# A change to a kernel

A Trainium2 kernel in raw Bass. Each change is traced through the code before it is run; then its result is given, and at the end why.

## The inputs

From the reference program:

~~~python
D_MODEL = 1024
BATCH = 1
SEQ = 512
DEPTH = 2
CHUNK = 64
Q_BLOCK = 128
N_MIXERS = 2
N_A = (DEPTH + 1) // 2
N_B = DEPTH // 2
MLA_HEADS = 8
MLA_NOPE = 128
MLA_ROPE = 64
MLA_V = 128
MLA_Q_RANK = 384
MLA_KV_RANK = 256
MLA_IN = MLA_Q_RANK + MLA_KV_RANK + MLA_ROPE
ROPE_THETA = 10000.0
DIFF_HEADS = 8
DIFF_HEAD_DIM = 64
DIFF_V = 2 * DIFF_HEAD_DIM
DIFF_IN = 3 * DIFF_HEADS * 2 * DIFF_HEAD_DIM
D_FF = -(-8 * D_MODEL // (3 * 256)) * 256
ALPHA = (2 * DEPTH) ** 0.25
BETA = (8 * DEPTH) ** -0.25
LN_EPS = 1e-5
RMS_EPS = 1e-6
NEG_BIG = -1e30
N_EVEN = (DEPTH + 1) // 2
N_ODD = DEPTH // 2
D_A = D_MODEL // 2
A_CONV = 3
D_B = D_MODEL // 2
POOL_WINDOWS = (2, 4, 8, 16)
POOL_GROUPS = len(POOL_WINDOWS)
POOL_GC = D_B // POOL_GROUPS
EV_IN = 3 * D_A + D_B
EV_MIX = D_A + D_B
D_C = D_MODEL // 2
HEAD_DIM = 64
H_C = D_C // HEAD_DIM
D_D = D_MODEL // 2
D_CONV = 31
OD_IN = 3 * D_C + H_C + 2 * D_D
OD_MIX = D_C + D_D
D_FF_2 = int(math.ceil((8 * D_MODEL / 3) / 256) * 256)
def setup_inputs(seed=0):
    out = dict(first_inputs(seed))
    for name, value in second_inputs(seed + 1).items():
        if name != "x":
            out[name + "_2"] = value
    return out
def setup_inputs(seed=0):
    import zlib
    import numpy as np
    out = dict(_drawn_inputs(seed))
    spreads = {}
    factors = {'mla_g_q': 8.0,
     'mla_g_kv': 8.0,
     'diff_lam_k1': 8.0,
     'diff_lam_q2': 8.0,
     'diff_g_sub': 23.6,
     'od_forget_b_2': 39.016,
     'od_dw_b_2': 8.0,
     'od_cn_g_2': 6.058,
     'od_cn_b_2': 8.0,
     'ev_pool_scale_2': 3.378}
    for name, (base, spread) in spreads.items():
        noise = np.random.default_rng([zlib.crc32(name.encode()), seed]).standard_normal(out[name].shape)
        drawn = base * np.exp(spread * noise) if base else spread * noise
        out[name] = __import__('jax').numpy.asarray(drawn.astype(out[name].dtype))
    for name, factor in factors.items():
        out[name] = (out[name] * factor).astype(out[name].dtype)
    return out
~~~

## The kernel

This version passes the check below. Parts that the changes do not touch are left out, as marked.

~~~python
import itertools
import math
from contextlib import ExitStack
import concourse.bass as bass
import numpy as np
from concourse import mybir
F32 = mybir.dt.float32
F32R = mybir.dt.float32r
ALU = mybir.AluOpType
ACT = mybir.ActivationFunctionType
P = 128
S = 512
NB = S // P
D = 1024
KD = D // P
# ... lines 16 to 21 left out
RING = 6144
HALF = 512
# ... lines 24 to 49 stand in the diff
RCOL = {"cos": 0, "sin": S, "mask": 2 * S}
OUT = (2048,) * 4
# ... lines 52 to 94 left out
        off = PLACED.get((name, i))
# ... lines 96 to 103 left out
    for u, (name, i, size, off, over) in enumerate(UNITS):
# ... lines 105 to 119 left out
    name, i, size, off, over = UNITS[u]
# ... lines 121 to 133 left out
for _u, (_name, _i, _size, _off, _over) in enumerate(UNITS):
# ... lines 135 to 157 left out
    def at(self, d=0):
        return self.n + d
    def add(self, k=1):
        self.n += k
def build(nc, x, xT, par, con, rcon, gb, w, out):
    ctx = ExitStack()
    with ctx:
        def sb(name, shape, dt=F32, stack=ctx):
            return stack.enter_context(nc.sbuf_tensor(name, shape, dt))
        def sem(name):
            return ctx.enter_context(nc.semaphore(name))
        parm = sb("parm", [P, NPAR])
# ... lines 170 to 175 left out
        lam = sb("lam", [P, 8])
# ... lines 177 to 184 left out
        idle = ExitStack()
        CL = sb("CL", [P, 5, S], F32R, idle)
        mVT = [sb(f"mVT{m}", [P, S], F32, idle) for m in range(2)]
        idle.close()
        X = sb("X", [P, NB, D])
        idle = ExitStack()
# ... lines 191 to 196 stand in the diff
        dVS = sb("dVS", [P, NB, S], F32, idle)
        idle.close()
        GB = sb("GB", [P, 2 * D])
        XH = sb("XH", [P, KD, S], F32R)
        XL = sb("XL", [P, KD, S], F32R)
        idle = ExitStack()
# ... lines 203 to 207 left out
        cons = sb("cons", [P, NCON])
# ... lines 209 to 213 left out
        relay = sb("relay", [1, 1])
        sb("pad1", [P, PADDING[1]])
# ... lines 216 to 221 stand in the diff
        idle = ExitStack()
        HH = sb("HH", [P, REST, S], F32R, idle)
        HL = sb("HL", [P, REST, S], F32R, idle)
        idle.close()
# ... lines 226 to 237 left out
        def attention_buffers(ph, tag, maps, y, pt=1):
# ... lines 239 to 245 left out
        ph = ExitStack()
# ... lines 247 to 263 left out
        ph = ExitStack()
# ... lines 265 to 275 left out
        ph = ExitStack()
# ... lines 277 to 281 left out
        idle = ExitStack()
# ... lines 283 to 290 left out
        ph = ExitStack()
        lf_stack = ExitStack()
        lfz, lfa, lfe, lfu, lfl, lfs, lfc, lf0 = (sb(f"lf{n}", [8, S], F32, lf_stack) for n in "zaeulsc0")
        lf_stack.close()
        fL = [[sb(f"fL{i}{m}", [P, S], F32, ph) for m in range(2)] for i in range(2)]
        fPT = [sb("fPT0", [P, NB, S], F32, ph), fPT1]
        idle = ExitStack()
        sgt = sb("sgt", [P, NB, 2 * P], F32, idle)
# ... lines 299 to 325 stand in the diff
        fB = [sq, fB1]
        fBD = [[b[:].rearrange("p (k q) -> p k q", q=P) for b in pair] for pair in ((shift, fBD0), (sqt, fBD1))]
        gate_rows = nc.dram_tensor("gate_rows", (8, S), F32, kind="Internal").ap()
        ph.close()
        bank = [ctx.enter_context(nc.psum_tensor(f"bank{i}", [P, S], F32)) for i in range(8)]
        par_in = sem("par_in")
        x_in = sem("x_in")
# ... lines 333 to 339 left out
        tile_free = sem("tile_free")
# ... lines 341 to 379 left out
        first_lo = sem("first_lo")
        x_split = sem("x_split")
# ... lines 382 to 393 stand in the diff
        rows_kept = sem("rows_kept")
        cn_ready = sem("cn_ready")
# ... lines 396 to 414 left out
        def _(sp):
# ... lines 416 to 421 left out
            sp.dma_start(parm[:], par).then_inc(par_in, 16)
            sp.dma_start(cons[:], con).then_inc(par_in, 16)
# ... lines 424 to 454 left out
        def _(act):
            unit, tiles, srcs, auxf, gates, small = (Count() for _ in range(6))
            def split_w(n=1):
                for _ in range(n):
                    name, i, size, off, overlaps = UNITS[unit.n]
                    arrivals = unit.n // SEMS + (1 if unit.n % SEMS else 0)
                    act.wait_ge(raw_ready[unit.n % SEMS], 16 * arrivals)
                    if overlaps >= 0:
                        act.wait_ge(w_used, overlaps + 1)
                    act.copy(whi[:, off:off + size], raw[:, off:off + size]).then_inc(hi_ready, 1)
                    unit.add()
            def split_block(q):
# ... lines 467 to 469 left out
                if q % 7 in SUMS:
                    act.wait_ge(bsum_ready, sums_to(q))
                    act.copy(whi[:, off:off + size], BS[:]).then_inc(bsum_hi, 1)
                else:
                    act.wait_ge(raw_ready[unit.n % SEMS], 16 * (unit.n // SEMS + (1 if unit.n % SEMS else 0)))
                    act.copy(whi[:, off:off + size], raw[:, off:off + size]).then_inc(bsum_hi, 1)
                unit.add()
            def split_x(dst, src):
                act.wait_ge(src_ready, srcs.at(1))
                act.copy(dst, src).then_inc(act_hi, 1)
                srcs.add()
            def split_at(dst, src, sem_, value):
                act.wait_ge(sem_, value)
                act.copy(dst, src).then_inc(act_hi, 1)
# ... lines 484 to 495 left out
            def split_left(q):
# ... lines 497 to 499 left out
                act.copy(AH[q % 2][:], left(q)).then_inc(asum_hi, 1)
            def ffn(last=False):
# ... lines 502 to 507 left out
                for n in range(2, FFN_UNITS - 1):
# ... lines 509 to 517 left out
                    if n < DOWN_AT and FFN_ORDER[n][0] == "gu":
                        j, i = FFN_ORDER[n][1], gates.n % 2
                        act.wait_ge(tile_done, tiles.at(1))
                        if gates.n >= 2:
                            act.wait_ge(tile_free, tiles.at(-2))
# ... lines 523 to 527 left out
                        if j >= 2 * CHUNK:
                            act.wait_ge(tile_free, tiles.at())
                            act.copy(HH[:, j - 2 * CHUNK, :], sil[i][:]).then_inc(act_hi, 1)
                            lows.add()
                        if j == 2:
                            for e in range(2):
                                earlies.add()
                                act.wait_ge(et_done, earlies.at())
                                act.copy(HF[0][:, e, :], bank[4 + e][:]).then_inc(eh_ready, 1)
# ... lines 537 to 545 left out
            act.activation(lam[:, 4:6], bank[4][:, 0:2], ACT.Exp).then_inc(small_act, 1)
            small.add()
            split_w()
            for j, b, t in LATENT_TILES:
                act.wait_ge(tile_done, t)
                act.activation(CH[:, j, :], bank[b][:], ACT.Copy, scale=pcol("g_c", j)).then_inc(act_hi, 1)
# ... lines 552 to 560 left out
            def exp_row(row, negcol, sumcol, out=None):
                rows_.add()
                act.wait_ge(lg_free, rows_.at())
                act.activation(row if out is None else out, row, ACT.Exp, bias=negcol, scale=-1.0, accum_out=sumcol).then_inc(exp_done, 1)
# ... lines 565 to 567 left out
            def scale_row(row, col):
                act.activation(row, row, ACT.Copy, scale=col).then_inc(p_ready, 1)
                probs.add()
            def keep_p(pt, b, qb):
# ... lines 572 to 574 left out
                act.copy(pt[:, 0:qb + 1, qb * P:n], bank[b][:, 0:n].rearrange("p (k q) -> p k q", q=P)).then_inc(tr_free, 1)
            split_w()
            tiles.add(7)
            def mla_high(p):
                for m in range(2):
                    vax.add()
                    act.wait_ge(va_done, vax.at())
                    act.copy(XH[:, 2 * p + m, :], bank[6 + m][:]).then_inc(oh_ready, 1)
# ... lines 583 to 609 left out
            def distances(h):
                slope = CCOL["slopes"] + h
                act.activation(dB[h % 2][:], dist, ACT.Copy, scale=cons[:, slope:slope + 1]).then_inc(db_ready, 1)
            def high_head(h):
                vax.add()
                act.wait_ge(va_done, vax.at())
                act.activation(YH[:, h, :], bank[7][:], ACT.Copy, scale=gsub[:]).then_inc(oh_ready, 1)
# ... lines 617 to 648 left out
            for t in range(NB):
                act.wait_ge(tile_done, tiles.at(t + 1))
                act.copy(ect[:, t, :], bank[t][:, 0:2 * P]).then_inc(ec_ready, 1)
# ... lines 652 to 661 left out
            for j in range(4):
                split_at(EAH[:, j, :], EY[:, j, :], tile_free, tiles.at(j - 3))
            lows.add(12)
            split_w(3)
# ... lines 666 to 685 stand in the diff
                act.activation(sgt[:, t, :], bank[t][:, 2 * P:4 * P], ACT.Sigmoid).then_inc(gate_done, 1)
# ... lines 687 to 698 stand in the diff
            act.activation(lfa[:], lfz[:], ACT.Abs).then_inc(small_act, 1)
            small.add()
            act.wait_ge(small_act, small.at())
            act.activation(lfs[:], lfa[:], ACT.Sigmoid).then_inc(small_act, 1)
            small.add()
            act.activation(lfe[:], lfa[:], ACT.Exp, scale=-1.0).then_inc(small_act, 1)
            act.wait_ge(small_dve, 2)
            act.activation(lfl[:], lfu[:], ACT.Ln).then_inc(small_act, 1)
# ... lines 707 to 713 stand in the diff
                ins.then_inc(conv_kept, 1)
            def keep_rows(t):
                act.wait_ge(to_rows, t + 1)
                act.copy(fz[t][:, 0:S], bank[3][:]).then_inc(rows_kept, 1)
            def keep_cols(c):
                act.wait_ge(to_cols, c + 1)
                act.copy(fC[:, c, :], bank[3][:]).then_inc(cols_kept, 1)
            def gate_biases(p):
                for m in range(2):
# ... lines 723 to 738 stand in the diff
            def odd_high(k):
                vax.add()
                act.wait_ge(va_done, vax.at())
                act.copy((fYH if k < 2 else XH)[:, k, :], bank[6][:]).then_inc(oh_ready, 1)
            for s in range(17):
                p, qb = divmod(s, 4)
                if s < 16:
# ... lines 746 to 753 left out
                    if qb == 0:
# ... lines 755 to 778 stand in the diff
                if qb == 1 and p < 3 or s in (12, 14):
                    split_w()
                if s == 12:
                    act.wait_ge(tile_free, tiles.at())
# ... lines 783 to 793 left out
        def _(pool):
            unit, his, whis = Count(), Count(), Count()
            def split_w(n=1):
                for _ in range(n):
                    name, i, size, off, overlaps = UNITS[unit.n]
                    pool.wait_ge(hi_ready, whis.at(1))
                    pool.tensor_tensor(wlo[:, off:off + size], raw[:, off:off + size],
                                       whi[:, off:off + size].bitcast(F32), ALU.subtract).then_inc(lo_ready, 1)
                    unit.add()
                    whis.add()
# ... lines 804 to 807 left out
            def split_x(dst, src, hi):
                pool.wait_ge(act_hi, his.at(1))
                pool.tensor_tensor(dst, src, hi.bitcast(F32), ALU.subtract).then_inc(act_lo, 1)
                his.add()
            vars_, norms = Count(), Count()
            def inverse_root():
                vars_.add()
                pool.wait_ge(var_ready, vars_.at())
                pool.tensor_tensor(root[:], st[:, 2 * NB:3 * NB], neg_half[:], ALU.pow).then_inc(root_ready, 1)
# ... lines 817 to 822 left out
            def split_left(q):
                pool.wait_ge(asum_hi, q + 1)
                pool.tensor_tensor(AL[q % 2][:], left(q), AH[q % 2][:].bitcast(F32), ALU.subtract).then_inc(asum_lo, 1)
# ... lines 826 to 889 left out
            layer_norm()
# ... lines 891 to 904 stand in the diff
            split_w()
            inverse_root()
            diagonal_biases(3)
            split_w(2)
            for k in (4, 5, 6, 7):
                split_x(XL[:, k, :], fC[:, k - 4, :], XH[:, k, :])
            split_w()
# ... lines 912 to 916 left out
        def _(pe):
            unit, tiles, los, aux, accs, norms, ins_, roots, probs, lgs, trs, vas = (Count() for _ in range(12))
            freed = {}
            used_up = [0]
            def begin_unit(retire=1):
                plain, q = KINDS[unit.n]
                if plain is not None:
                    pe.wait_ge(lo_ready, plain)
                else:
                    pe.wait_ge(bsum_lo, q + 1)
                off = UNITS[unit.n][3]
                used_up[0] += retire if unit.n else 0
                unit.add()
                return off
# ... lines 931 to 934 left out
            def claim(b):
                if b in freed:
                    pe.wait_ge(*freed[b])
# ... lines 938 to 945 left out
            def tile(b, offs, xh=XH, xl=XL):
                claim(b)
                for k, off in enumerate(offs):
                    ins = product(bank[b][:], off, xh[:, k, :], xl[:, k, :], k == 0, k == len(offs) - 1)
                tile_end(ins, b)
# ... lines 951 to 973 left out
            def unit_into(banks):
                off = begin_unit()
                for t, b in enumerate(banks):
                    tile(b, [off + (k * len(banks) + t) * P for k in range(KD)])
# ... lines 978 to 1018 left out
            def v_transposes(b, src, ready):
                pe.wait_ge(tile_free, ready)
# ... lines 1021 to 1086 left out
            def early_units(b0=4, behind=1):
                def part(t, i, off):
                    rows, out, ks = slice(t * P, (t + 1) * P), bank[b0 + t][:], range(4 * i, 4 * i + 4)
# ... lines 1090 to 1092 left out
                    for k in ks:
                        cols = slice(off + k % 4 * HALF, off + k % 4 * HALF + HALF)
# ... lines 1095 to 1097 left out
                    for k in ks:
                        cols = slice(off + k % 4 * HALF, off + k % 4 * HALF + HALF)
# ... lines 1100 to 1165 left out
            def strassen(q):
                off, i = begin_unit(), q % 2
                pe.wait_ge(asum_lo, q + 1)
                for r in range(2):
                    b, rows = 4 + 2 * i + r, slice(r * P, (r + 1) * P)
                    claim(b)
                    for k in range(4):
                        cols = slice(off + k * HALF, off + (k + 1) * HALF)
# ... lines 1174 to 1233 left out
            pe.matmul(bank[4][:, 0:2], ones[:], lam[:, 0:2], start=True, stop=True).then_inc(small_pe, 1)
# ... lines 1235 to 1246 left out
            pe.wait_ge(tile_free, 2)
# ... lines 1248 to 1251 left out
            for k in range(3):
                pe.wait_ge(tile_free, 4 + k)
# ... lines 1254 to 1264 left out
            for s in range(16):
                p, qb = divmod(s, 4)
                i, n = p % 2, (qb + 1) * P
                if qb == 0:
                    pe.wait_ge(tile_free, tiles.at())
# ... lines 1270 to 1318 left out
            def diff_attend(h):
                pe.wait_ge(tr_free, trs.n)
                claim(7)
                v, cols = (dVS, slice(h * P, (h + 1) * P)) if h < 4 else (dV[h % 2], slice(0, P))
# ... lines 1323 to 1332 left out
            for s in range(32):
                h, j = divmod(s, 4)
                i, n = h % 2, (j + 1) * P
                if j == 0:
                    pe.wait_ge(tile_free, tiles.at(-1 if h in (2, 4, 6) else 0))
# ... lines 1338 to 1389 left out
            pe.wait_ge(tile_free, tiles.at(-1))
# ... lines 1391 to 1407 left out
            unit_into((6, 7))
            def mixed(k):
                return (EPH[:, k, :], EPL[:, k, :]) if k < 4 else (EAH[:, k - 4, :], EAL[:, k - 4, :])
            for ks in OUT_KS:
# ... lines 1412 to 1424 stand in the diff
                for c in range(4):
                    ins = pe.transpose(bank[3][:, c * P:(c + 1) * P], fC[:, c, t * P:(t + 1) * P], ident)
                ins.then_inc(to_rows, 1)
                freed[3] = (rows_kept, t + 1)
            def cols_of(c):
                pe.wait_ge(rows_scaled, NB)
                claim(3)
                for t in range(NB):
                    ins = pe.transpose(bank[3][:, t * P:(t + 1) * P], fz[t][:, c * P:(c + 1) * P], ident)
                ins.then_inc(to_cols, 1)
                freed[3] = (cols_kept, c + 1)
            def odd_attend(p):
                pe.wait_ge(tr_free, trs.n)
                claim(6)
                for kb in range(NB):
                    for m in range(2):
                        half = slice(64 * m, 64 * m + 64)
                        ins = pe.matmul(bank[6][half, kb * P:S], fV[p % 2][:, kb, half], fPT[m][:, kb, kb * P:S],
                                        start=kb == 0, stop=kb == NB - 1)
# ... lines 1444 to 1455 stand in the diff
                if k == 3:
                    pe.wait_ge(tile_free, gated)
# ... lines 1458 to 1470 stand in the diff
                return (fYH[:, k, :], fYL[:, k, :]) if k < 2 else attended(k)
            def odd_out(k):
                place = (ODD_SETS[0] + ODD_SETS[1]).index(k) % 4
                out_k(off, place, *mixed_odd(k), out_ready[k], k == 0, k == 3)
            for s in range(16):
                p, qb = divmod(s, 4)
                i, n = p % 2, (qb + 1) * P
                if qb == 0:
                    pe.wait_ge(tile_free, tiles.at())
# ... lines 1480 to 1489 left out
                if p < 3:
                    pair_steps(off, ODD_SLOTS[2 * qb])
                    if qb == 3:
# ... lines 1493 to 1502 stand in the diff
                    pair_steps(off, ODD_SLOTS[2 * qb + 1])
                if s == 14:
# ... lines 1505 to 1514 stand in the diff
            odd_out(2)
            odd_attend(3)
# ... lines 1517 to 1519 left out
        def _(dve):
# ... lines 1521 to 1526 left out
            def take(op, n=1):
                dve.wait_ge(tile_done, tiles.at(n))
                op().then_inc(tile_free, n)
                tiles.add(n)
# ... lines 1531 to 1559 left out
            def low_half(t, d, banks):
                dve.wait_ge(xh_ready, 8 * norms.n + 2 * t + d + 1)
                cols = slice(t * P, (t + 1) * P)
                dve.tensor_tensor(XL[:, 4 * d:4 * d + 4, cols], bank[banks[(2 * t + d) % 4]][:].rearrange("p (k q) -> p k q", q=P),
                                  XH[:, 4 * d:4 * d + 4, cols].bitcast(F32), ALU.subtract).then_inc(xl_ready, 1)
            def token_norm(b0, tbanks, scale):
# ... lines 1566 to 1569 left out
                for t in range(NB):
# ... lines 1571 to 1579 left out
                    for d in range(2):
                        dve.scalar_tensor_tensor(xhalf(t, d), xhalf(t, d), moment[:, t, 0:1], GB[:, d * HALF:(d + 1) * HALF],
                                                 ALU.subtract, ALU.mult).then_inc(step, 1)
                        steps.add()
                    dve.wait_ge(troot_ready, 4 * norms.n + t + 1)
                    for d in range(2):
                        dve.wait_ge(step, steps.at(d - 1))
                        dve.scalar_tensor_tensor(xhalf(t, d), xhalf(t, d), troot[:, t:t + 1], GB[:, D + d * HALF:D + (d + 1) * HALF],
                                                 ALU.mult, ALU.add).then_inc(xn_ready, 1)
# ... lines 1589 to 1597 left out
            def block_sum(q):
# ... lines 1599 to 1604 left out
                dve.tensor_tensor(BS[:], raw[:, own:own + 2048], raw[:, prev:prev + 2048],
                                  ALU.add if PRODUCTS[q % 7][4] > 0 else ALU.subtract).then_inc(bsum_ready, 1)
            def low_block(q):
# ... lines 1608 to 1610 left out
                dve.tensor_tensor(wlo[:, off:off + 2048], src, whi[:, off:off + 2048].bitcast(F32), ALU.subtract).then_inc(bsum_lo, 1)
            def left_sum(q):
                first, second, sign = PRODUCTS[q % 7][0:3]
                c = q // 7 % 2
                if sign:
                    if q:
                        dve.wait_ge(asum_lo, 7 * ((q - 1) // 7) + max(i for i in LEFT_SUMS if i <= (q - 1) % 7) + 1)
                    dve.wait_ge(tile_free, tiles.at())
                    dve.wait_ge(eh_ready, earlies.at())
                    dve.tensor_tensor(AS[:], corner(c, *first), corner(c, *second),
                                      ALU.add if sign > 0 else ALU.subtract).then_inc(asum_ready, 1)
# ... lines 1622 to 1689 left out
            def normalise(A, i, qb, col):
# ... lines 1691 to 1695 left out
                dve.tensor_scalar(row, row, A["rinv"][:, col:col + 1], None, ALU.mult).then_inc(p_ready, 1)
# ... lines 1697 to 1708 left out
            dve.tensor_tensor(wlo[:, 3072:6144], raw[:, 3072:6144], whi[:, 3072:6144].bitcast(F32),
                              ALU.subtract).then_inc(dve_split, 1)
            dve.wait_ge(par_in, 48)
            dve.tensor_tensor(lam[:, 0:2], parm[:, PCOL["lam"]:PCOL["lam"] + 4:2], parm[:, PCOL["lam"] + 1:PCOL["lam"] + 4:2],
                              ALU.mult).then_inc(small_dve, 1)
            dve.tensor_scalar(gsub[:], pcol("g_sub"), 1.0 - LAMBDA_INIT, None, ALU.mult)
            cosT, sinT, maskT = (rtab[:, RCOL[n]:RCOL[n] + S] for n in ("cos", "sin", "mask"))
            def rope(dst, b):
                dve.wait_ge(tile_done, tiles.at(1))
                for q in range(4):
                    a, o = 32 * q, 32 * (q ^ 1)
                    dve.tensor_tensor(shift[o:o + 32, :], bank[b][a:a + 32, :], sinT[a:a + 32, :], ALU.mult).then_inc(step, 1)
# ... lines 1721 to 1723 left out
                dve.wait_ge(tile_free, tiles.at())
# ... lines 1725 to 1783 left out
            def weights_of_row(s, j):
# ... lines 1785 to 1790 left out
                dve.scalar_tensor_tensor(dL[i][0][:, 0:n], second[:, 0:n], ratio[:, i:i + 1], dL[i][0][:, 0:n],
                                         ALU.mult, ALU.add).then_inc(p_ready, 1)
                link(dve.tensor_scalar(es[:, e:e + 1], rowsum[:, c:c + 1], rowsum[:, c:c + 1], RMS_EPS, ALU.mult, ALU.mult))
            def head_squares(h):
# ... lines 1795 to 1803 left out
                dve.scalar_tensor_tensor(st[:, 2 * NB:3 * NB], tvar[:], 1.0 / P, es[:, e:e + NB], ALU.mult, ALU.add).then_inc(var_ready, 1)
# ... lines 1805 to 1850 left out
            def pool_tile(i):
# ... lines 1852 to 1854 left out
                dve.wait_ge(tile_free, tiles.at())
# ... lines 1856 to 1861 left out
                link(dve.tensor_tensor(EP[:, i, 0:PADW], src[:, PADW:2 * PADW], cons[:, CCOL["invcnt"] + 16 * i:CCOL["invcnt"] + 16 * i + 16], ALU.mult))
                dve.tensor_tensor(EP[:, i, 0:PADW], EP[:, i, 0:PADW], eu[0][:, PADW:2 * PADW], ALU.subtract).then_inc(src_ready, 1)
# ... lines 1864 to 1878 left out
            for i in (2, 3):
                b = (6, 4)[i - 2]
                copy_tile(ec[:], b)
                dve.wait_ge(tile_free, tiles.at())
                take(lambda: dve.tensor_tensor(ez[:, 2:2 + S], bank[b + 1][:], ec[:], ALU.mult))
                dve.wait_ge(tile_free, tiles.at())
                conv_tile(i)
            los.add(4)
            for i in range(4):
                take(lambda: dve.tensor_scalar(EY[:, 4 + i, :], bank[i][:], pcol("pool_s", i), None, ALU.mult))
            for i in range(4):
                take(lambda: dve.tensor_tensor(EY[:, i, :], bank[4 + i][:], EY[:, i, :], ALU.mult))
# ... lines 1891 to 1910 stand in the diff
                        ins = dve.scalar_tensor_tensor(acc, fz[i][:, k:k + S], wk, acc, ALU.mult, ALU.add)
                    if k < TAPS - 1:
# ... lines 1913 to 1931 stand in the diff
            dve.wait_ge(small_dve, 2)
            link(dve.scalar_tensor_tensor(lfc[:], lfu[:], 1.0, lfe[:], ALU.subtract, ALU.subtract))
            link(dve.scalar_tensor_tensor(lfc[:], lfc[:], -1.0 / HD_SCALE, lfs[:], ALU.mult, ALU.mult))
            smalls.add()
            dve.wait_ge(small_act, smalls.at())
# ... lines 1937 to 1946 stand in the diff
                dve.wait_ge(lg_done, lgs.at(1))
# ... lines 1948 to 1954 left out
                dve.tensor_tensor_reduce(
                    out=out[:, n0:n0 + P], in0=bank[b][:, n0:n0 + P], in1=fBD[s // 4 % 2][m][:, qb, :], scale=-HD_SCALE,
                    scalar=first, op0=ALU.add, op1=ALU.min, accum_out=negmax[:, col:col + 1]).then_inc(lg_free, 1)
            def row_stats(t):
                dve.wait_ge(rows_kept, t + 1)
# ... lines 1960 to 1966 stand in the diff
                o, c = (p + 1) % 2, 2 * (s % 2)
# ... lines 1968 to 1975 left out
                if qb == 1 and p in (1, 2):
                    ohs.add()
                    dve.wait_ge(oh_ready, ohs.at())
                    take_value(lambda: dve.tensor_tensor(fYL[:, p - 1, :], bank[6][:], fYH[:, p - 1, :].bitcast(F32), ALU.subtract))
                if s in (13, 16):
                    low_value(2 if s == 13 else 3, 6)
# ... lines 1982 to 1993 stand in the diff
                    dve.wait_ge(root_ready, roots.at())
                    dve.scalar_tensor_tensor(st[:, 3 * NB:4 * NB], moment[:, :, 0], -1.0, root[:], ALU.mult, ALU.mult).then_inc(cn_ready, 1)
            assert not taps_left
# ... lines 1997 to 1999 left out
def host_layout(inp):
# ... lines 2001 to 2055 left out
    w["od_early"] = early.reshape(2, 4, P, HALF).transpose(0, 2, 1, 3).reshape(2, P, 2048)
    w["od_glu"] = glu[2:]
    w["od_in"] = win[:, 0:1536].reshape(KD, P, 3, 4, P)[:, :, vqk].transpose(3, 1, 0, 2, 4).reshape(4, P, 3072)
    m = f(inp["od_w_out_2"])[0].reshape(KD, P, D)
# ... lines 2060 to 2070 stand in the diff
        for layer in range(2):
            for kind in ("ln_mix", "ln_ffn"):
                row = np.concatenate([f(inp[f"{kind}_g{tag}"])[layer], f(inp[f"{kind}_b{tag}"])[layer]])
                norms.append(np.broadcast_to(row, (P, 2 * D)))
    return w, par, np.stack(norms)
def constants():
    p = np.arange(P)[:, None]
    con = np.zeros((P, NCON), np.float32)
# ... lines 2079 to 2084 stand in the diff
        con[:, CCOL["invcnt"] + 16 * g:CCOL["invcnt"] + 16 * g + 16] = 1.0 / np.minimum(np.arange(16) + 1, win)
    con[:, CCOL["slopes"]:CCOL["slopes"] + 8] = -2.0 ** -np.arange(1, 9) / HD_SCALE
    inv = np.float32(10000.0) ** (-np.arange(0, ROPE, 2, dtype=np.float32) / np.float32(ROPE))
# ... lines 2088 to 2092 left out
def kernel(**inputs):
# ... lines 2094 to 2096 left out
    con, rcon = constants()
# ... lines 2098 to 2107 left out
~~~

## The check

Each version is built for the chip and then run in the instruction-level simulator with its race detector on. The run must end, and the outputs must be finite and agree with the reference within bounds. A version can fail by a data race, a semaphore race, a deadlock, NaN or inf, wrong values, a read of memory that it has not written, or a refusal by the build. The simulator fills memory that was never written with NaN and refuses most reads of bytes that still belong to an earlier tile.

## Change 1, to the kernel above

~~~diff
--- before.py
+++ after.py
@@ -24,26 +24,28 @@
 ALPHA = 4.0 ** 0.25
 LN_EPS, RMS_EPS = 1e-5, 1e-6
 NEG = -1e30
-GLU_BANKS = ((0, 1), (0, 1), (2, 0), (1, 2))
+GLU_BANKS = ((0, 1), (0, 1), (0, 1), (2, 3))
 BIG = 3.0e38
 MLA_SCALE = (NOPE + ROPE) ** -0.5
 HD_SCALE = 64 ** -0.5
 LAMBDA_INIT = 0.8 - 0.6 * math.exp(-0.3)
 TAPS = 31
-CONV_BANK = (7, 4, 5, 3)
-DIAGONALS = 4
+CONV_BANK = (7, 5, 3, 4)
+BLOCKED = (0, 3)
+TAP_BLOCKS = 8
+SPAN = 4 * (TAP_BLOCKS - 1) + S
 COUNTS = (D // 2, QR, KVR, P)
 WINDOWS = (2, 4, 8, 16)
 PADC, PADW = TAPS - 1, 16
-PADDING = (56, 136)
+PADDING = (56, 104)
 PCOL, _n = {}, 0
 for _name, _w in (("g_c", 5), ("g_sub", 1), ("conv_w", 12), ("pool_s", 4),
-                  ("dw_w", 4 * TAPS), ("dw_b", 4), ("cn_g", 4), ("cn_b", 4), ("lam", 4), ("f_b", 1)):
+                  ("dw_w", 2 * TAPS), ("dw_b", 4), ("cn_g", 4), ("cn_b", 4), ("lam", 4), ("f_b", 1), ("taps", 32 * len(BLOCKED))):
     PCOL[_name] = _n
     _n += _w
 NPAR = _n
 CCOL, _n = {}, 0
-for _name, _w in (("ident", P), ("dist", S), ("causal", P), ("invcnt", 64), ("slopes", 8)):
+for _name, _w in (("ident", P), ("dist", S), ("causal", P), ("invcnt", 64), ("slopes", 8), ("stack", 32)):
     CCOL[_name] = _n
     _n += _w
 NCON = _n
@@ -191,6 +193,9 @@
         fPT1 = sb("fPT1", [P, NB, S], F32, idle)
         idle.close()
         idle = ExitStack()
+        TD = [sb(f"TD{i}", [P, 32, 32], F32, idle) for i in range(len(BLOCKED))]
+        idle.close()
+        idle = ExitStack()
         mPT1 = sb("mPT1", [P, NB, S], F32, idle)
         idle.close()
         idle = ExitStack()
@@ -216,6 +221,9 @@
         ident = cons[:, CCOL["ident"]:CCOL["ident"] + P]
         dist = cons[:, CCOL["dist"]:CCOL["dist"] + S]
         causal = cons[:, CCOL["causal"]:CCOL["causal"] + P]
+        stack = cons[:, CCOL["stack"]:CCOL["stack"] + 32]
+        def pcol_block(name, i):
+            return parm[:, PCOL[name] + 32 * i:PCOL[name] + 32 * i + 32]
         def pcol(name, i=0):
             return parm[:, PCOL[name] + i:PCOL[name] + i + 1]
         ph = ExitStack()
@@ -299,27 +307,21 @@
         zt = sb("zt", [P, NB, 2 * P], F32, idle)
         idle.close()
         fC = sb("fC", [P, 4, S], F32, ph)
+        idle = ExitStack()
+        ZS = [sb(f"ZS{i}", [P, 4, SPAN], F32, idle) for i in range(len(BLOCKED))]
+        idle.close()
         fYH = sb("fYH", [P, 2, S], F32R, ph)
         fQ = [sb(f"fQ{i}", [P, S], F32, ph) for i in range(2)]
         fK = [sb(f"fK{i}", [P, S], F32, ph) for i in range(2)]
         fV = [sb(f"fV{i}", [P, NB, P], F32, ph) for i in range(2)]
         fVT = sb("fVT", [P, S], F32, ph)
-        idle = ExitStack()
-        fB1 = [sb(f"fB1{m}", [P, S], F32, idle) for m in range(2)]
-        idle.close()
-        dg = [sb(f"dg{i}", [P, 2 * P], F32R, ph) for i in range(DIAGONALS)]
+        fB1 = [sb(f"fB1{m}", [P, S], F32, ph) for m in range(2)]
         idle = ExitStack()
         fBD0 = sb("fBD0", [P, S], F32, idle)
         idle.close()
         cum = sb("cum", [8, S], F32, ph)
-        fz = [sb(f"fz{i}", [P, PADC + S], F32, ph) for i in range(4)]
-        idle = ExitStack()
-        fYL = sb("fYL", [P, 2, S], F32R, idle)
-        idle.close()
-        fzH = sb("fzH", [P, PADC + S], F32R, ph)
-        fzL = sb("fzL", [P, PADC + S], F32R, ph)
-        cwH = sb("cwH", [P, TAPS], F32R, ph)
-        cwL = sb("cwL", [P, TAPS], F32, ph)
+        fz = [sb(f"fz{i}", [P, PADC + S + 2], F32, ph) for i in range(4)]
+        fYL = sb("fYL", [P, 2, S], F32R, ph)
         partmax = sb("partmax", [P, 4], F32, ph)
         fBD1 = sb("fBD1", [P, S], F32, ph)
         fsig = sqt
@@ -382,12 +384,10 @@
         rope_ready = sem("rope_ready")
         gz_done = sem("gz_done")
         z_kept = sem("z_kept")
-        z_high = sem("z_high")
-        z_low = sem("z_low")
-        cw_hi = sem("cw_hi")
-        cw_lo = sem("cw_lo")
-        dg_ready = sem("dg_ready")
-        dg_used = sem("dg_used")
+        zs_in = [sem(f"zs_in{i}") for i in range(len(BLOCKED))]
+        z_padded = sem("z_padded")
+        td_ready = sem("td_ready")
+        blocks_done = sem("blocks_done")
         conv_done = sem("conv_done")
         conv_kept = sem("conv_kept")
         to_rows = sem("to_rows")
@@ -666,20 +666,16 @@
             layer_norm((0, 1, 2, 3), True)
             ffn()
             layer_norm((4, 5, 6, 7), True)
-            def diagonals(ks):
-                for k in ks:
-                    if k >= DIAGONALS:
-                        act.wait_ge(dg_used, k - DIAGONALS + 1)
-                    d = dg[k % DIAGONALS]
-                    act.activation(d[:, 0:P], ident, ACT.Copy, scale=cwH[:, k:k + 1].bitcast(F32))
-                    act.activation(d[:, P:2 * P], ident, ACT.Copy, scale=cwL[:, k:k + 1]).then_inc(dg_ready, 1)
+            def spread_taps(n):
+                z = fz[BLOCKED[n]]
+                for j in range(4):
+                    act.dma_start(ZS[n][32 * j:32 * j + 32, :, :], z[:, j:j + SPAN].rearrange("(g c) x -> c g x", g=4)).then_inc(zs_in[n], 16)
             def sigmoid(i):
                 act.wait_ge(tile_done, tiles.at(2))
                 act.wait_ge(tile_free, tiles.at())
                 act.activation(fsig[:], bank[GLU_BANKS[i][1]][:], ACT.Sigmoid).then_inc(gate_done, 1)
                 gates.add()
                 tiles.add(2)
-            act.copy(cwH[:], parm[:, PCOL["dw_w"]:PCOL["dw_w"] + 4 * TAPS:4]).then_inc(cw_hi, 1)
             split_w()
             for t in range(NB):
                 act.wait_ge(tile_done, tiles.at(t + 1))
@@ -687,12 +683,12 @@
             gates.add(NB)
             tiles.add(NB)
             split_w()
-            act.wait_ge(gz_done, 1)
-            act.copy(fz[1][:, PADC:], bank[5][:]).then_inc(z_kept, 1)
-            act.wait_ge(gz_done, 2)
-            act.copy(fzH[:, PADC:], bank[6][:]).then_inc(z_high, 1)
-            act.wait_ge(cw_lo, 1)
-            diagonals(range(0, 20))
+            for e, b in ((0, 6), (1, 5)):
+                act.wait_ge(gz_done, e + 1)
+                act.copy(fz[e][:, PADC:PADC + S], bank[b][:]).then_inc(z_kept, 1)
+            act.wait_ge(z_padded, 1)
+            act.wait_ge(z_kept, 1)
+            spread_taps(0)
             split_w()
             tiles.add(1)
             act.wait_ge(tile_free, tiles.at())
@@ -707,7 +703,7 @@
             small.add(2)
             def keep_conv(i, sem_, value):
                 act.wait_ge(sem_, value)
-                if i == 0:
+                if i in BLOCKED:
                     ins = act.activation(fC[:, i, :], bank[CONV_BANK[i]][:], ACT.Identity, bias=pcol("dw_b", i))
                 else:
                     ins = act.copy(fC[:, i, :], bank[CONV_BANK[i]][:])
@@ -723,16 +719,17 @@
                     h = 2 * p + m
                     act.dma_start(fB[p % 2][m][:], gate_rows[h:h + 1, :].to_broadcast([P, S])).then_inc(gate_in[p % 2], 16)
             sigmoid(2)
-            diagonals(range(20, 24))
+            split_w()
             act.wait_ge(cum_ready, 1)
             act.dma_start(gate_rows, cum[:]).then_inc(rows_out, 16)
-            diagonals(range(24, TAPS))
             act.wait_ge(rows_out, 16)
             gate_biases(0)
+            sigmoid(3)
+            act.wait_ge(tile_free, tiles.at())
+            spread_taps(1)
             keep_conv(1, conv_done, 1)
-            keep_conv(0, dg_used, TAPS)
-            split_w()
-            sigmoid(3)
+            keep_conv(0, blocks_done, 1)
+            keep_conv(3, blocks_done, 2)
             split_w()
             keep_conv(2, conv_done, 2)
             tiles.add(3)
@@ -755,24 +752,22 @@
                         vax.add()
                 if qb == 1 and p:
                     odd_high(p - 1)
+                if s in (3, 4):
+                    keep_rows((1, 3)[s - 3])
                 if s in (6, 7):
-                    keep_rows((1, 3)[s - 6])
-                if s in (9, 10):
-                    keep_cols((0, 2)[s - 9])
+                    keep_cols((0, 2)[s - 6])
                 for m in range(2) if s else ():
                     keep_p(fPT[m], 6 + m, (s - 1) % 4)
+                if s in (2, 3):
+                    keep_rows((0, 2)[s - 2])
                 if s == 5:
-                    keep_conv(3, conv_done, 3)
-                if s in (5, 6):
-                    keep_rows((0, 2)[s - 5])
-                if s == 8:
                     act.wait_ge(cn_ready, 1)
                     for t in range(NB):
                         act.activation(fz[t][:, 0:S], fz[t][:, 0:S], ACT.Identity, bias=st[:, 3 * NB + t:3 * NB + t + 1],
                                        scale=root[:, t:t + 1]).then_inc(rows_scaled, 1)
-                if s in (9, 10):
-                    keep_cols((1, 3)[s - 9])
-                if s == 11:
+                if s in (6, 7):
+                    keep_cols((1, 3)[s - 6])
+                if s == 8:
                     act.wait_ge(cols_kept, 4)
                     for c in range(4):
                         act.activation(fC[:, c, :], fC[:, c, :], ACT.Silu, bias=pcol("cn_b", c), scale=pcol("cn_g", c)).then_inc(swished, 1)
@@ -891,14 +886,20 @@
             ffn()
             layer_norm()
             pool.wait_ge(xn_ready, 2 * norms.n)
-            split_w(4)
+            def tap_weights(i):
+                pool.tensor_tensor(TD[i][:], stack.unsqueeze(1).to_broadcast([P, 32, 32]),
+                                   pcol_block("taps", i).unsqueeze(2).to_broadcast([P, 32, 32]), ALU.mult).then_inc(td_ready, 1)
+            split_w(3)
+            tap_weights(0)
+            tap_weights(1)
+            split_w(2)
             def diagonal_biases(p):
                 pool.wait_ge(gate_in[p % 2], 32 * (p // 2 + 1))
                 for m in range(2):
                     pool.tensor_tensor(fBD[p % 2][m], fB[p % 2][m][:].rearrange("p (k q) -> p k q", q=P),
                                        causal.unsqueeze(1).to_broadcast([P, NB, P]), ALU.add).then_inc(gate_ready, 1)
             diagonal_biases(0)
-            split_w(2)
+            split_w()
             diagonal_biases(1)
             split_w()
             diagonal_biases(2)
@@ -1412,13 +1413,16 @@
                 out_steps(begin_unit(), ks, mixed)
             out_units(mixed)
             ffn(True)
-            def conv_taps(ks):
-                for k in ks:
-                    pe.wait_ge(dg_ready, k + 1)
-                    d, z = dg[k % DIAGONALS], slice(k, k + S)
-                    pe.matmul(bank[7][:], d[:, 0:P], fzH[:, z], start=k == 0, stop=False)
-                    pe.matmul(bank[7][:], d[:, 0:P], fzL[:, z], start=False, stop=False)
-                    pe.matmul(bank[7][:], d[:, P:2 * P], fzH[:, z], start=False, stop=k == TAPS - 1).then_inc(dg_used, 1)
+            def conv_blocks(i):
+                b = CONV_BANK[BLOCKED[i]]
+                pe.wait_ge(td_ready, i + 1)
+                pe.wait_ge(zs_in[i], 64)
+                claim(b)
+                for k in range(TAP_BLOCKS):
+                    for g in range(4):
+                        ins = pe.matmul(bank[b][32 * g:32 * g + 32, :], TD[i][:, 4 * k + g, :], ZS[i][:, g, 4 * k:4 * k + S],
+                                        start=k == 0, stop=k == TAP_BLOCKS - 1)
+                ins.then_inc(blocks_done, 1)
             def rows_of(t):
                 pe.wait_ge(conv_kept, 4)
                 claim(3)
@@ -1444,12 +1448,12 @@
                 value_end(ins, 6)
                 out_ready[p] = (va_free, vas.n)
             def z_transposes():
-                for e, b in ((1, 5), (0, 6)):
+                for e, b in ((0, 6), (1, 5)):
                     claim(b)
                     for t in range(NB):
                         ins = pe.transpose(bank[b][:, t * P:(t + 1) * P], zt[:, t, e * P:(e + 1) * P], ident)
                     ins.then_inc(gz_done, 1)
-                freed[5], freed[6] = (z_kept, 1), (z_low, 1)
+                freed[6], freed[5] = (z_kept, 1), (z_kept, 2)
             off, gated = begin_unit(), tiles.at()
             claim(2)
             for k in range(KD):
@@ -1458,13 +1462,11 @@
                     z_transposes()
                 ins = product(bank[2][:], off + k * P, XH[:, k, :], XL[:, k, :], k == 0, k == KD - 1)
             tile_end(ins, 2)
-            pe.wait_ge(z_low, 1)
-            claim(7)
-            conv_taps(range(0, 16))
             unit_into(GLU_BANKS[2])
-            conv_taps(range(16, TAPS))
-            freed[3], freed[4], freed[5], freed[7] = ((conv_kept, n) for n in (4, 1, 3, 2))
             unit_into(GLU_BANKS[3])
+            conv_blocks(0)
+            conv_blocks(1)
+            freed[5], freed[7], freed[4], freed[3] = ((conv_kept, n + 1) for n in range(4))
             unit_into((0, 6, 7))
             out_ready = {k: (act_lo, los.at(k - 3)) for k in (4, 5, 6, 7)}
             def mixed_odd(k):
@@ -1493,10 +1495,10 @@
                         pair_steps(off, ODD_SLOTS[7])
                 elif qb:
                     odd_out((1, 5, 7)[qb - 1])
+                if s in (3, 4):
+                    rows_of((1, 3)[s - 3])
                 if s in (6, 7):
-                    rows_of((1, 3)[s - 6])
-                if s in (9, 10):
-                    cols_of((0, 2)[s - 9])
+                    cols_of((0, 2)[s - 6])
                 for m in range(2) if s else ():
                     p_transposes(6 + m, fL[(s - 1) % 2][m], (s - 1) % 4 + 1)
                 if p < 3 and qb < 3:
@@ -1505,10 +1507,10 @@
                     off = begin_unit()
                 if p == 3 and qb < 3:
                     odd_out((0, 4, 6)[qb])
-                if s in (5, 6):
-                    rows_of((0, 2)[s - 5])
-                if s in (9, 10):
-                    cols_of((1, 3)[s - 9])
+                if s in (2, 3):
+                    rows_of((0, 2)[s - 2])
+                if s in (6, 7):
+                    cols_of((1, 3)[s - 6])
             los.add(4)
             for m in range(2):
                 p_transposes(6 + m, fL[1][m], NB)
@@ -1891,20 +1893,21 @@
             los.add(KD)
             out_projection()
             ffn()
-            for z in (fzH, fzL):
-                dve.memset(z[:, 0:PADC].bitcast(F32), 0.0)
-            for z in fz[1:]:
-                dve.memset(z[:, 0:PADC], 0.0)
+            for i, z in enumerate(fz):
+                pad = dve.memset(z[:, 0:PADC], 0.0)
+                if i in BLOCKED:
+                    pad = dve.memset(z[:, PADC + S:], 0.0)
+            pad.then_inc(z_padded, 1)
             def glu(i):
                 dve.wait_ge(gate_done, gates.at(1))
                 gates.add()
-                take(lambda: dve.tensor_tensor(fz[i][:, PADC:], fsig[:], bank[GLU_BANKS[i][0]][:], ALU.mult), 2)
+                take(lambda: dve.tensor_tensor(fz[i][:, PADC:PADC + S], fsig[:], bank[GLU_BANKS[i][0]][:], ALU.mult), 2)
                 dve.wait_ge(tile_free, tiles.at())
-            taps_left = [(i, k) for i in range(1, 4) for k in range(TAPS)]
+            taps_left = [(i, k) for i in (1, 2) for k in range(TAPS)]
             def taps(n):
                 for _ in range(n):
                     i, k = taps_left.pop(0)
-                    acc, wk = bank[CONV_BANK[i]][:], pcol("dw_w", 4 * k + i)
+                    acc, wk = bank[CONV_BANK[i]][:], pcol("dw_w", 2 * k + i - 1)
                     if k == 0:
                         ins = dve.tensor_scalar(acc, fz[i][:, 0:S], wk, pcol("dw_b", i), ALU.mult, ALU.add)
                     else:
@@ -1913,19 +1916,14 @@
                         link(ins)
                     else:
                         ins.then_inc(conv_done, 1)
-            dve.wait_ge(cw_hi, 1)
-            dve.tensor_tensor(cwL[:], parm[:, PCOL["dw_w"]:PCOL["dw_w"] + 4 * TAPS:4], cwH[:].bitcast(F32), ALU.subtract).then_inc(cw_lo, 1)
             for t in range(NB):
                 dve.wait_ge(gate_done, gates.at(t + 1))
                 take(lambda: dve.tensor_tensor(zt[:, t, :], sgt[:, t, :], bank[t][:, 0:2 * P], ALU.mult))
             gates.add(NB)
-            dve.wait_ge(z_high, 1)
-            dve.tensor_tensor(fzL[:, PADC:], bank[6][:], fzH[:, PADC:].bitcast(F32), ALU.subtract).then_inc(z_low, 1)
-            dve.wait_ge(z_kept, 1)
-            taps(3)
             take(lambda: dve.tensor_scalar(lfz[:], bank[2][0:8, :], parm[0:8, PCOL["f_b"]:PCOL["f_b"] + 1], None, ALU.add))
             link(dve.memset(lf0[:], 0.0))
-            taps(21)
+            dve.wait_ge(z_kept, 2)
+            taps(10)
             smalls.add(3)
             dve.wait_ge(small_act, smalls.at())
             dve.tensor_scalar(lfu[:], lfe[:], 1.0, None, ALU.add).then_inc(small_dve, 1)
@@ -1937,10 +1935,11 @@
             link(dve.scalar_tensor_tensor(lfz[:], lfz[:], 0.0, lfl[:], ALU.min, ALU.subtract))
             link(dve.scalar_tensor_tensor(lfz[:], lfz[:], -1.0 / HD_SCALE, lfc[:], ALU.mult, ALU.add))
             dve.tensor_tensor_scan(cum[:], lfz[:], lf0[:], 0.0, ALU.add, ALU.add).then_inc(cum_ready, 1)
-            taps(TAPS - 24)
+            taps(6)
             glu(2)
-            taps(TAPS)
+            taps(11)
             glu(3)
+            taps(TAPS - 27)
             def forget_logits(s, m, qb, col, b):
                 n0 = qb * P
                 out = fL[s % 2][m]
@@ -1960,7 +1959,7 @@
                 link(dve.bn_stats(stats[:, t, 0, :], fz[t][:, 0:S]))
                 link(dve.bn_aggr(moment[:, t, :], stats[:, t, 0:1, :]))
             for t in range(3):
-                taps((0, 2, 5)[t])
+                taps((19, 6, 6)[t])
                 copy_tile((fVT, fQ[0], fK[0])[t][:], (0, 6, 7)[t])
             for s in range(17):
                 p, qb = divmod(s, 4)
@@ -1982,12 +1981,12 @@
                 for t in finished(ODD_SLOTS[2 * qb] + ODD_SLOTS[2 * qb + 1], (KD,) * 3) if p < 3 else ():
                     copy_tile((fVT, fQ[o], fK[o])[t][:], t)
                 taps(min(5, len(taps_left)))
-                if s == 6:
+                if s == 3:
                     row_stats(0)
-                if s == 7:
+                if s == 4:
                     row_stats(1)
                     row_stats(2)
-                if s == 8:
+                if s == 5:
                     row_stats(3)
                     dve.tensor_scalar(st[:, 2 * NB:3 * NB], moment[:, :, 1], LN_EPS, None, ALU.add).then_inc(var_ready, 1)
                     roots.add()
@@ -2060,11 +2059,13 @@
     w["od_o"] = down(np.concatenate([m[k] for k in ODD_SETS[0] + ODD_SETS[1]]), (4, 4))
     cols = lambda a: f(a).reshape(-1, P).T
     pad = lambda a: np.pad(f(a).reshape(-1, 1), ((0, P - f(a).size), (0, 0)))
+    dw = np.concatenate([f(inp["od_dw_w_2"]).reshape(TAPS, D // 2), np.zeros((4 * TAP_BLOCKS - TAPS, D // 2), np.float32)])
+    blocked = [dw[:, i * P:(i + 1) * P].reshape(TAP_BLOCKS, 4, 4, 32).transpose(1, 3, 0, 2).reshape(P, 32) for i in BLOCKED]
     par = np.concatenate([
         cols(inp["mla_g_q"]), cols(inp["mla_g_kv"]), cols(inp["diff_g_sub"]), cols(inp["ev_conv_w_2"]),
-        cols(inp["ev_pool_scale_2"]), cols(inp["od_dw_w_2"]), cols(inp["od_dw_b_2"]), cols(inp["od_cn_g_2"]),
+        cols(inp["ev_pool_scale_2"]), cols(inp["od_dw_w_2"]).reshape(P, TAPS, 4)[:, :, 1:3].reshape(P, -1), cols(inp["od_dw_b_2"]), cols(inp["od_cn_g_2"]),
         cols(inp["od_cn_b_2"]), pad(inp["diff_lam_q1"]), pad(inp["diff_lam_k1"]), pad(inp["diff_lam_q2"]),
-        pad(inp["diff_lam_k2"]), pad(inp["od_forget_b_2"])], 1)
+        pad(inp["diff_lam_k2"]), pad(inp["od_forget_b_2"])] + blocked, 1)
     assert par.shape == (P, NPAR)
     norms = []
     for tag in ("", "_2"):
@@ -2079,6 +2080,7 @@
     con[:, CCOL["ident"]:CCOL["ident"] + P] = np.eye(P)
     x = np.arange(S)[None, :]
     hidden = (x - (S - P)) // 64 > p // 64
+    con[:, CCOL["stack"]:CCOL["stack"] + 32] = p % 32 == np.arange(32)[None, :]
     con[:, CCOL["dist"]:CCOL["dist"] + S] = np.where(hidden, 1e32, np.abs(p + (S - P) - x))
     con[:, CCOL["causal"]:CCOL["causal"] + P] = np.where(np.arange(P)[None, :] > p, NEG, 0.0)
     for g, win in enumerate(WINDOWS):
~~~

### Trace

1. The hunks in order.
- Constants: `GLU_BANKS`, `CONV_BANK=(7,5,3,4)`, `BLOCKED=(0,3)`, `SPAN=540`, `PADDING`, and the parameter and constant columns.
- SBUF: `TD` in the `fPT1`/`GB` place, `ZS` over `fYH` onward, `fB1` and `fYL` made permanent, `fz` widened to 544, and `dg`, `fzH`, `fzL`, `cwH`, `cwL` removed.
- Semaphores: `zs_in`, `z_padded`, `td_ready`, `blocks_done` replace six.
- ACT: `spread_taps` DMAs, two z copies, a new `keep_conv` order, earlier row and column steps.
- Pool: `tap_weights`, and `split_w` regrouped.
- PE: `conv_blocks`, a new `freed` map, moved `rows_of`/`cols_of`.
- DVE: taps for channels 1 and 2 only, moved statistics.
- Host: `blocked` weights, `stack` constant.

2. Column layout. Old `NPAR` is 5+1+12+4+124+4+4+4+4+1 = 163. The new one replaces 124 by 62 and adds 64, giving 165, or 8 bytes more. `cons` gains 32 floats and `PADDING[1]` loses 32. For DVE, `cols(...).reshape(P, TAPS, 4)[:, :, 1:3]` puts tap k of channel block i at 2k+i-1, which is what `pcol("dw_w", 2 * k + i - 1)` reads for i = 1, 2. Closed.

3. Blocked arithmetic. The host reshape has axes (k, j, g, c), transposed to (j, c, k, g), so row 32j+c, column 4k+g is the weight of tap 4k+j, channel 32g+c. `TD[p, m, n]` multiplies it by `p % 32 == n`. With `ZS[32j+c, g, x] = z[32g+c, j+x]`, the matmul at (k, g) adds w[4k+j]·z[32g+n, 4k+j+t] into partition 32g+n. First trip k=0 has taps 0-3, k=3 has 12-15, and k=7 has 28-31 with tap 31 zero. The intended mapping is right.

4. Does the zero tap meet NaN? Its largest column is 3+28+511 = 542. `dve.memset(z[:, PADC + S:], 0.0)` writes 542 and 543 for blocks 0 and 3. The `ZS` slice ends at 28+512 = 540, inside `SPAN`; the DMA source ends at 3+540 = 543, inside 544. Closed.

5. Is the data ready for the DMAs? The last memset belongs to i=3 and carries `z_padded`; DVE is a strict FIFO. ACT writes `fz[0]`, increments `z_kept`, then waits `z_padded` 1 and `z_kept` 1. For block 3, `sigmoid(3)` adds two tiles and `act.wait_ge(tile_free, tiles.at())` requires `glu(3)`'s increment of 2. Each `zs_in[i]` receives 4×16 = 64, and PE waits for 64, the full total, so no partial count is used.

6. Are the DMA operands legal? The source is `z[:, j:j+SPAN].rearrange("(g c) x -> c g x", g=4)`: dim 0 steps one partition over 32, and the next dim steps 32 partitions. The Trainium skill's DMA page warns that an SBUF-side pattern whose non-leading dim steps partitions builds and runs, but on silicon applies the later step inside the same partition row. Under that reading, g=1 begins 32·544·4 = 69632 bytes away from the intended row's start in the same partition, and the convolution would be wrong or would read foreign bytes. Under the pattern's flat indexing, g reaches partitions 32, 64 and 96 as intended. The printed code does not show which reading the simulator uses. The page says this form is built, so a build refusal is not its statement. This remains an open risk.

7. Can `ZS` collide with its successors? It takes 2·4·540·4 = 17280 bytes. `fYH`, `fQ`, `fK`, `fV` take 16384, so the last 896 bytes lie in `fVT`; `fB1` begins at 18432. The first successor write is the copy to `fVT` from bank 0, which waits for the tile of `unit_into((0, 6, 7))`. PE issues that after both `conv_blocks`, and matmuls complete in program order. The early `gate_biases(0)` uses `fB[0]`, which is `sq`. Closed.

8. Can `TD` collide? Its 8192 bytes share `GB`. Pool first waits `xn_ready` at `2 * norms.n`. The visible DVE increment is on each final `GB` use; eight per norm agrees if Pool's counter advances per token block, since DVE waits `troot_ready` at `4 * norms.n + t + 1`. `fPT1` is first written at s=1 from PE transposes after the blocks. PE waits `td_ready` i+1. No conflict appears in the printed lines.

9. Space in the odd phase. Four `dg` of 1024 bytes are replaced by two `fB1` of 2048. `fz` grows 4·8 = 32 bytes. `fzH`, `fzL`, `cwH`, `cwL` were 2168·2+124·2 = 4584 bytes and `fYL` is 4096. This phase does not grow.

10. Matmul legality and flags. Stationary is [128, 32], moving [128, 512] fp32, output 32 partitions by one bank at starts 0, 32, 64, 96. Each g starts a group in the same bank but another quadrant. The Trainium skill's PSUM page makes zero regions per bank and quadrant, so the four `start` flags do not clear one another. Only the last matmul increments, and completion is in order.

11. Banks. z0 goes to bank 6 and z1 to bank 5, with `z_kept` 1 and 2 matching the ACT loop. DVE waits `z_kept` 2 before accumulating channel 1 in bank 5. GLU 3 uses banks 2 and 3; bank 3 is read by `sigmoid(3)`, and DVE passes its `gate_done` before channel 2 begins there. `keep_conv` order 1, 0, 3, 2 empties banks 5, 7, 4, 3; `freed` assigns 1, 2, 3, 4 in exactly that order.

12. Tap counts. Channel 1 gets 10+6+11+4 = 31. Channel 2 gets 19+6+6 = 31. Thus `conv_done` reaches 2 before the copy from bank 7. PE needs only `conv_kept` 2 to fill bank 7, and this depends on channel 1 and block 0. No cycle there.

13. Weight splits. ACT now makes its fourth split before `gate_biases(0)`, and Pool its fifth before `diagonal_biases(0)`: both moved by one. Could ACT's moved split wait on a unit that PE retires only after `conv_blocks(1)`, itself waiting for `spread_taps(1)`? The ring offsets and the lines that increment `w_used` are left out. The later sequence still has two ACT splits after `sigmoid(2)`, so totals agree. No cycle is shown.

14. Rows and columns. PE makes row 0 at s=2, rows 1 and 2 at s=3, row 3 at s=4; ACT keeps them in the same order. DVE measures at 3, 4, 5, and scaling follows `cn_ready` at s=5. Columns 0, 1 occur at s=6 and 2, 3 at s=7, with Silu at s=8 after `cols_kept` 4. `rows_kept` 4 precedes scaling through the statistics. Closed.

15. Weighing. Weights, padding, banks, counts and aliases close together. The riskiest access is the partition-stepping source in `spread_taps`. Its arrival is ordered by `pe.wait_ge(zs_in[i], 64)`, but its addressing closes only under flat indexing in the simulator. On silicon the warning stands. The forecast is a pass in the simulator with substantial doubt left for that operand; the unseen ring overlap is a lesser doubt.

Verdict before the run: it passes the check (chance of passing: 64 in 100).

### Result

The version was refused by the build.

~~~text
AssertionError: Cannot rearrange SBTensorHandle or PSumTensorHandle across different partitions
  line 2107, in kernel: build(nc, ap["x"], ap["xT"], ap["par"], ap["con"], ap["rcon"], ap["gb"], {k: ap[f"w_{k}"] for k in w}, out)
  line 454, in build: @block.scalar
  line 691, in _: spread_taps(0)
  line 672, in spread_taps: act.dma_start(ZS[n][32 * j:32 * j + 32, :, :], z[:, j:j + SPAN].rearrange("(g c) x -> c g x", g=4)).then_inc(zs_in[n], 16)
~~~

## Trying a fix

The build refuses the source of the DMA in `spread_taps(0)`. Step 6 suspects this operand's addressing on silicon, but sees no refusal. `z` is `fz[0]`, an SBUF tensor with 128 partitions; `rearrange("(g c) x -> c g x", g=4)` splits that leading dim and moves `g`, a step of 32 partitions, behind `c`. An SBUF operand takes its partitions from dim 0 alone, so the rewritten line of the change cannot be expressed. A repair has to supply one copy per pair of `j` and `g`, from rows 32g to 32g+31 into rows 32j to 32j+31 of `ZS`, slot `g`. That makes 16 DMAs of 16 counts each, so PE must wait for 256 instead of 64. The call `spread_taps(1)` shares the line; no other printed line of the change regroups partitions.

~~~diff
--- before.py
+++ after.py
@@ -670,5 +670,6 @@
                 z = fz[BLOCKED[n]]
                 for j in range(4):
-                    act.dma_start(ZS[n][32 * j:32 * j + 32, :, :], z[:, j:j + SPAN].rearrange("(g c) x -> c g x", g=4)).then_inc(zs_in[n], 16)
+                    for g in range(4):
+                        act.dma_start(ZS[n][32 * j:32 * j + 32, g, :], z[32 * g:32 * g + 32, j:j + SPAN]).then_inc(zs_in[n], 16)
             def sigmoid(i):
                 act.wait_ge(tile_done, tiles.at(2))
@@ -1417,5 +1418,5 @@
                 b = CONV_BANK[BLOCKED[i]]
                 pe.wait_ge(td_ready, i + 1)
-                pe.wait_ge(zs_in[i], 64)
+                pe.wait_ge(zs_in[i], 256)
                 claim(b)
                 for k in range(TAP_BLOCKS):
~~~

Each source now steps partitions only in dim 0, and both sides are 32 rows by 540 columns, so the refusal should go. The 16 copies fill every slot of `ZS` that the matmuls read, and 256 is their full total, so no partial count is trusted. No buffer grows. What remains is what the refusal hid: the left-out ring order of the moved weight splits, and older users of the bytes under `ZS` and `TD`. A pass is likelier than not. Chance of passing: 73 in 100.

The patched version deadlocked.

~~~text
DeadlockException: Deadlock detected!
simulate(): machine quiescent with 33 timeline(s) still parked — deadlock:
  core 0 I-12390: parked on SemWait { wait: SyncWait { sync_type: semaphore, id: 174, ant_name: Some("rows_scaled"), wait_mode: sem_ge_imm, wait_value: Some(4), wait_reg: None }, receive_overhead_ns: 12 }
  core 0 I-17329: parked on SemWait { wait: SyncWait { sync_type: semaphore, id: 149, ant_name: Some("root_ready"), wait_mode: sem_ge_imm, wait_value: Some(11), wait_reg: None }, receive_overhead_ns: 7 }
  core 0 I-17331: parked on DeviceAcquire { device: Engine { engine: DVE, component: WAIT_STAGE }, role: OTHER, parts: DeviceParts { mask: 65535, mode: 0 } }
  core 0 I-17333: parked on DeviceAcquire { device: Engine { engine: DVE, component: WAIT_STAGE }, role: OTHER, parts: DeviceParts { mask: 65535, mode: 0 } }
[cut]
~~~

### A second try, on top of the first

The refusal is gone; a fault it hid shows. Of 33 parked timelines, the cut message shows DVE at `root_ready` 11 and another at `rows_scaled` 4, which PE's `cols_of` awaits. The change moved the variance and ACT's `cn_ready` wait from s=8 to s=5. Pool reaches `inverse_root()` only after `diagonal_biases(2)` and one more `split_w()`. That split is likely ACT's split at s=5, which ACT issues below its `cn_ready` wait. The circle is ACT for DVE, DVE for Pool, Pool for ACT. At s=8 that split already lay behind. The remedy is to run `inverse_root()` before `diagonal_biases(2)`: p=2 biases serve s=8 onward, and their place may wait on ACT too.

~~~diff
--- before.py
+++ after.py
@@ -904,7 +904,7 @@
             diagonal_biases(1)
             split_w()
+            inverse_root()
             diagonal_biases(2)
             split_w()
-            inverse_root()
             diagonal_biases(3)
             split_w(2)
~~~

DVE raises `var_ready` at s=5 before it parks, and the biases for p=1 were needed to get there, so Pool can now raise `root_ready` without a further split from ACT. Then `cn_ready`, the four `rows_scaled` and the columns follow. All counts keep their totals. The risk is that left-out lines make an earlier split wait on ACT beyond s=5, or that values or a race behind the deadlock are wrong. A pass is likelier than not. Chance of passing: 77 in 100.

The patched version passed the check.

The last run confirms both patches together; the first alone deadlocked, the second was not run alone, and the patched version was not run on a chip. They cure the refusal and the deadlock. Each block now takes 16 copies in place of 4, and `diagonal_biases(2)` and the next split wait behind `inverse_root()`. One copy per pair of `j` and `g` is one repair and not the only one: a regrouping through DRAM is another. That the split pairs with ACT's at s=5, and that the p=2 biases may wait on ACT, rests on left-out lines. So does the second try's claim that no further split is needed: one `split_w()` still stands between `diagonal_biases(1)` and `inverse_root()`, and the passing run shows only that ACT feeds it in time.

## Why change 1 failed

For the refusal, the library's own message decides. The Trainium skill's SBUF page gives the principle behind it: an operand's partitions come from dim 0 alone. Before the change, no printed view of an on-chip tile split its partitions.

For the deadlock, the rule is that an engine's stream runs in order, so a wait holds back everything behind it. Moving a wait earlier is safe only if nothing that its signal needs stands behind it. Waiting for the statistics at s=8 had kept that true.

On a chip. The build refuses this version, so no program exists and nothing reaches a chip.

The trace in hindsight. Step 6 found the exact operand and kept wrong addressing as a risk, but not a refusal. It says: "The page says this form is built, so a build refusal is not its statement". That is true of the DMA page, but it does not settle what the library's own `rearrange` accepts. Step 15 then forecast a pass on flat indexing. The SBUF page takes partitions from dim 0 alone, and the DMA page advises blocking "with separate DMAs or on the DRAM side". The passing kernel's printed on-chip rearrangements, such as `"p (k q) -> p k q"`, leave p whole. Refusal belonged among the outcomes.

Step 14 missed the second fault. It followed rows, statistics and columns through PE, ACT and DVE, and ended "Closed", without following `var_ready` to Pool. There `split_w()` stands before `inverse_root()`, while ACT's split at s=5 stands below the moved wait. Step 13 looked for a cycle through the splits, but only around `conv_blocks(1)`. The exact pairing of splits rests on left-out lines, yet the printed orders showed the risk.

The byte sums in steps 7 to 9, the tap counts in step 12 and the bank order in step 11 recount correctly.

To carry over. When a change regroups an on-chip tile, check whether the rearrangement moves part of the partition axis of an SBUF or PSUM handle into a later dim. If it does, expect a refusal by the library; for a DMA, use separate DMAs or a regrouping on a DRAM side instead. When a change moves a wait earlier, follow its signal back through every engine and check that no step of that chain needs work queued behind the wait.
